# Projection phase reordered: gate projections for token groups 2 and 3 moved ahead of groups 0 and 1, index weights loaded twice, later rounds and their interleaving redrawn

A Trainium2 kernel in Tile, reviewed for correctness before it was run.

## The reference

~~~python
import jax, jax.numpy as jnp
from jax import lax
import numpy as np
D_MODEL = 1024
BATCH = 1
SEQ = 2048
DEPTH = 1
HEAD_DIM = 64
RWKV_HEADS = 8
RWKV_WIDTH = RWKV_HEADS * HEAD_DIM
DECAY_LORA = 32
AAA_LORA = 32
ATTN_HEADS = 8
ATTN_WIDTH = ATTN_HEADS * HEAD_DIM
MIX_WIDTH = RWKV_WIDTH + ATTN_WIDTH
Q_RANK = 256
KV_RANK = 128
IDX_HEADS = 4
IDX_DIM = 64
TOPK_MAX = 256
Q_BLOCK = 128
NORM_EPS = 1e-6
LN_EPS = 1e-5
GN_EPS = 64e-5
SHIFT_SIZES = [RWKV_WIDTH, RWKV_WIDTH, RWKV_WIDTH, DECAY_LORA, AAA_LORA]
SHIFT_COLS = sum(SHIFT_SIZES)
IN_SIZES = [SHIFT_COLS, RWKV_WIDTH, Q_RANK, KV_RANK, IDX_DIM, IDX_HEADS, ATTN_WIDTH]
IN_COLS = sum(IN_SIZES)
SHIFT_SPLITS = np.cumsum(SHIFT_SIZES)[:-1].tolist()
IN_SPLITS = np.cumsum(IN_SIZES)[:-1].tolist()
kernel_name = "hymba_rwkv7_dsa_hybrid"
def rmsnorm(x, g):
    xf = x.astype(jnp.float32)
    y = xf * lax.rsqrt(jnp.mean(xf * xf, axis=-1, keepdims=True) + NORM_EPS)
    return (y * g.astype(jnp.float32)).astype(x.dtype)
def layernorm(x, g, b):
    xf = x.astype(jnp.float32)
    mu = jnp.mean(xf, axis=-1, keepdims=True)
    var = jnp.mean(jnp.square(xf - mu), axis=-1, keepdims=True)
    y = (xf - mu) * lax.rsqrt(var + LN_EPS)
    return (y * g.astype(jnp.float32) + b.astype(jnp.float32)).astype(x.dtype)
def rwkv7_scan(r, decay, k, v, kk, a):
    B, T, H, D = r.shape
    tm = lambda t: jnp.moveaxis(t, 1, 0)
    def step(S, inp):
        r_t, w_t, k_t, v_t, kk_t, a_t = inp
        sa = jnp.einsum('bhij,bhj->bhi', S, -kk_t)
        S = (S * w_t[:, :, None, :]
             + sa[..., None] * (kk_t * a_t)[:, :, None, :]
             + v_t[..., None] * k_t[:, :, None, :])
        return S, jnp.einsum('bhij,bhj->bhi', S, r_t)
    S0 = jnp.zeros((B, H, D, D), jnp.float32)
    _, y = lax.scan(step, S0, (tm(r), tm(decay), tm(k), tm(v), tm(kk), tm(a)))
    return jnp.moveaxis(y, 0, 1)
def rwkv7_branch(p_shift, gate, mu_shift, w0, w_up, a0, a_up, k_k, k_a, r_k, gn_g, gn_b):
    B, T, _ = p_shift.shape
    f32 = jnp.float32
    prev = jnp.pad(p_shift, ((0, 0), (1, 0), (0, 0)))[:, :-1]
    xs = p_shift + (prev - p_shift) * mu_shift
    r, k, v, wd, ad = jnp.split(xs, SHIFT_SPLITS, axis=-1)
    wlog = -jax.nn.softplus(-(w0 + jnp.tanh(wd) @ w_up)) - 0.5
    decay = jnp.exp(-jnp.exp(wlog.astype(f32)))
    a = jax.nn.sigmoid((a0 + ad @ a_up).astype(f32))
    heads = lambda t: t.astype(f32).reshape(B, T, RWKV_HEADS, HEAD_DIM)
    r, k, v, a, decay = heads(r), heads(k), heads(v), heads(a), heads(decay)
    kk = k * k_k.astype(f32)
    kk = kk / jnp.maximum(jnp.sqrt(jnp.sum(kk * kk, axis=-1, keepdims=True)), 1e-12)
    k = k * (1.0 + (a - 1.0) * k_a.astype(f32))
    y = rwkv7_scan(r, decay, k, v, kk, a)
    mu = jnp.mean(y, axis=-1, keepdims=True)
    var = jnp.mean(jnp.square(y - mu), axis=-1, keepdims=True)
    y = (y - mu) * lax.rsqrt(var + GN_EPS) * gn_g.astype(f32) + gn_b.astype(f32)
    y = y + jnp.sum(r * k * r_k.astype(f32), axis=-1, keepdims=True) * v
    y = y.reshape(B, T, RWKV_WIDTH).astype(gate.dtype)
    return y * jax.nn.silu(gate)
def dsa_branch(q_down, kv_down, k_idx_raw, w_idx, gate, q_norm_g, kv_norm_g,
               w_uq, w_uk, w_uv, w_qidx, kidx_g, kidx_b):
    B, T, _ = q_down.shape
    f32 = jnp.float32
    c_q = rmsnorm(q_down, q_norm_g)
    c_kv = rmsnorm(kv_down, kv_norm_g)
    q = (c_q @ w_uq).reshape(B, T, ATTN_HEADS, HEAD_DIM)
    q_abs = jnp.einsum('bthd,hrd->bthr', q, w_uk) * (HEAD_DIM ** -0.5)
    q_idx = (c_q @ w_qidx).reshape(B, T, IDX_HEADS, IDX_DIM)
    k_idx = layernorm(k_idx_raw, kidx_g, kidx_b).astype(f32)
    w_i = w_idx * (IDX_HEADS ** -0.5)
    topk = min(TOPK_MAX, T // 4)
    nb = T // Q_BLOCK
    blocks = lambda t: jnp.moveaxis(t.reshape(B, nb, Q_BLOCK, *t.shape[2:]), 1, 0)
    key_pos = jnp.arange(T)
    def attend(args):
        qa, qi, wi, t0 = args
        q_pos = t0 + jnp.arange(Q_BLOCK)
        causal = key_pos[None, :] <= q_pos[:, None]
        logits = jnp.einsum('bqhd,bsd->bqhs', qi.astype(f32), k_idx)
        score = jnp.einsum('bqh,bqhs->bqs', wi.astype(f32), jax.nn.relu(logits))
        score = jnp.where(causal[None], score, -jnp.inf)
        _, idx = lax.top_k(score, topk)
        c_sel = jax.vmap(lambda c, i: c[i])(c_kv, idx).astype(f32)
        valid = idx <= q_pos[None, :, None]
        s = jnp.einsum('bqhr,bqkr->bhqk', qa.astype(f32), c_sel)
        s = jnp.where(valid[:, None], s, -jnp.inf)
        p = jax.nn.softmax(s, axis=-1)
        return jnp.einsum('bhqk,bqkr->bqhr', p, c_sel)
    o_lat = lax.map(attend, (blocks(q_abs), blocks(q_idx), blocks(w_i), jnp.arange(nb) * Q_BLOCK))
    o_lat = jnp.moveaxis(o_lat, 0, 1).reshape(B, T, ATTN_HEADS, KV_RANK).astype(gate.dtype)
    o = jnp.einsum('bthr,hrd->bthd', o_lat, w_uv).reshape(B, T, ATTN_WIDTH)
    return o * jax.nn.silu(gate)
def hybrid_layer(x, norm_g, w_in, mu_shift, w0, w_up, a0, a_up, k_k, k_a, r_k, gn_g, gn_b,
                 q_norm_g, kv_norm_g, w_uq, w_uk, w_uv, w_qidx, kidx_g, kidx_b, w_out):
    xn = rmsnorm(x, norm_g)
    p = xn @ w_in
    p_shift, g_rwkv, q_down, kv_down, k_idx_raw, w_idx, g_attn = jnp.split(p, IN_SPLITS, axis=-1)
    y_rwkv = rwkv7_branch(p_shift, g_rwkv, mu_shift, w0, w_up, a0, a_up, k_k, k_a, r_k, gn_g, gn_b)
    y_attn = dsa_branch(q_down, kv_down, k_idx_raw, w_idx, g_attn, q_norm_g, kv_norm_g,
                        w_uq, w_uk, w_uv, w_qidx, kidx_g, kidx_b)
    y = jnp.concatenate([y_rwkv, y_attn], axis=-1) @ w_out
    return x + y
def setup_inputs(seed: int = 0) -> dict:
    key = jax.random.key(seed)
    ks = jax.random.split(key, 24)
    L = DEPTH
    f32 = jnp.float32
    nrm = lambda k, shape, scale: scale * jax.random.normal(k, shape, f32)
    gain = lambda k, shape: 1.0 + 0.05 * jax.random.normal(k, shape, f32)
    hd = (L, RWKV_HEADS, HEAD_DIM)
    return {
        "x": nrm(ks[0], (BATCH, SEQ, D_MODEL), 1.0),
        "norm_g": gain(ks[1], (L, D_MODEL)),
        "w_in": nrm(ks[2], (L, D_MODEL, IN_COLS), D_MODEL ** -0.5),
        "mu_shift": jax.random.uniform(ks[3], (L, SHIFT_COLS), f32),
        "w0": jax.random.uniform(ks[4], (L, RWKV_WIDTH), f32, -2.0, 2.0),
        "w_up": nrm(ks[5], (L, DECAY_LORA, RWKV_WIDTH), 0.5 * DECAY_LORA ** -0.5),
        "a0": nrm(ks[6], (L, RWKV_WIDTH), 0.5),
        "a_up": nrm(ks[7], (L, AAA_LORA, RWKV_WIDTH), 0.5 * AAA_LORA ** -0.5),
        "k_k": 0.85 + 0.05 * jax.random.normal(ks[8], hd, f32),
        "k_a": gain(ks[9], hd),
        "r_k": nrm(ks[10], hd, 0.1),
        "gn_g": gain(ks[11], hd),
        "gn_b": nrm(ks[12], hd, 0.02),
        "q_norm_g": gain(ks[13], (L, Q_RANK)),
        "kv_norm_g": gain(ks[14], (L, KV_RANK)),
        "w_uq": nrm(ks[15], (L, Q_RANK, ATTN_WIDTH), Q_RANK ** -0.5),
        "w_uk": nrm(ks[16], (L, ATTN_HEADS, KV_RANK, HEAD_DIM), KV_RANK ** -0.5),
        "w_uv": nrm(ks[17], (L, ATTN_HEADS, KV_RANK, HEAD_DIM), KV_RANK ** -0.5),
        "w_qidx": nrm(ks[18], (L, Q_RANK, IDX_HEADS * IDX_DIM), Q_RANK ** -0.5),
        "kidx_g": gain(ks[19], (L, IDX_DIM)),
        "kidx_b": nrm(ks[20], (L, IDX_DIM), 0.02),
        "w_out": nrm(ks[21], (L, MIX_WIDTH, D_MODEL), MIX_WIDTH ** -0.5),
        "final_g": gain(ks[22], (D_MODEL,)),
    }
def reference(x, norm_g, w_in, mu_shift, w0, w_up, a0, a_up, k_k, k_a, r_k, gn_g, gn_b,
              q_norm_g, kv_norm_g, w_uq, w_uk, w_uv, w_qidx, kidx_g, kidx_b, w_out, final_g):
    for l in range(DEPTH):
        x = hybrid_layer(x, norm_g[l], w_in[l], mu_shift[l], w0[l], w_up[l], a0[l], a_up[l],
                         k_k[l], k_a[l], r_k[l], gn_g[l], gn_b[l], q_norm_g[l], kv_norm_g[l],
                         w_uq[l], w_uk[l], w_uv[l], w_qidx[l], kidx_g[l], kidx_b[l], w_out[l])
    return rmsnorm(x, final_g)
_drawn_inputs = setup_inputs
def setup_inputs(seed=0):
    import zlib
    import numpy as np
    out = dict(_drawn_inputs(seed))
    spreads = {}
    factors = {'k_k': 200.0,
     'gn_g': 9.408,
     'gn_b': 24.479,
     'q_norm_g': 6.994,
     'kv_norm_g': 8.0,
     'kidx_g': 7.665,
     'kidx_b': 8.0,
     'w_up': 2.828,
     'k_a': 2.845,
     'r_k': 2.78}
    for name, (base, spread) in spreads.items():
        noise = np.random.default_rng([zlib.crc32(name.encode()), seed]).standard_normal(out[name].shape)
        drawn = base * np.exp(spread * noise) if base else spread * noise
        out[name] = __import__('jax').numpy.asarray(drawn.astype(out[name].dtype))
    for name, factor in factors.items():
        out[name] = (out[name] * factor).astype(out[name].dtype)
    return out
~~~

## The kernel before

This version passed the check below.

Parts that the change does not touch are left out, as marked.

~~~python
from contextlib import ExitStack, contextmanager
import concourse.bass as bass
import concourse.tile as tile
from concourse import mybir
from concourse._compat import with_exitstack
F32 = mybir.dt.float32
F32R = mybir.dt.float32r
BF16 = mybir.dt.bfloat16
I32 = mybir.dt.int32
U16 = mybir.dt.uint16
F16 = mybir.dt.float16
AF = mybir.ActivationFunctionType
OP = mybir.AluOpType
AX = mybir.AxisListType
PSUM = bass.MemoryType.PSUM
T = 2048
D = 1024
NB = 16
NG = 4
KD = 8
HD = 64
NP = 4
TOPK = 256.0
BIG = 2.0 ** 100
STEPS = 12
LOW = -3.0e38
DEC = 0.6065306597126334
C_R, C_K, C_V, C_WD, C_GR, C_QD, C_KV, C_KI, C_WI, C_GA = (
    0, 512, 1024, 1536, 1600, 2112, 2368, 2496, 2560, 2564)
@with_exitstack
def kernel_body(ctx: ExitStack, tc: tile.TileContext, x, norm_g, w_in, mu_shift, w0, w_up, a0, a_up,
# ... lines 32 to 34 left out
    V, S, G, PE = nc.vector, nc.scalar, nc.gpsimd, nc.tensor
# ... lines 36 to 40 left out
    consts = ctx.enter_context(tc.tile_pool(name="consts", bufs=1))
    def const(shape, dt, name):
        return consts.tile(shape, dt, name=name, tag=name)
# ... lines 44 to 117 left out
    def pools(stack, name, side):
        return (stack.enter_context(tc.tile_pool(name=name, bufs=1, side=side, reuse_waits="tile")),
                stack.enter_context(tc.tile_pool(name=name + "p", bufs=1, side=side, space=PSUM, reuse_waits="tile")))
    with ExitStack() as left, ExitStack() as right:
        env = dict(locals())
        with ExitStack() as sl:
            env["ps_"], env["pss"] = pools(sl, "pS", "left")
            with ExitStack() as sr:
                env["pa"], env["ps"] = pools(sr, "pX", "right")
                phase_as(env)
            sr = ExitStack()
            env["pr"], env["psr"] = pools(sr, "pR", "right")
            phase_r(env)
            sr.close()
        env["pa"], env["ps"] = pools(left, "pT", "left")
        with later(2):
            behind = phase_t(env)
        env["pa"], env["ps"] = pools(right, "pW", "right")
        V.tensor_reduce(any_bad, bad, axis=AX.X, op=OP.max)
        rows = env["ps"].tile([128, 512], F32, name="rows", tag="po", bufs=3)
        PE.matmul(rows[0:1, 0:1], any_bad, ones1, start=True, stop=True)
        V.tensor_scalar(flag, rows[0:1, 0:1], 0.5, None, op0=OP.is_gt)
        with later(3):
            phase_w(env, behind)
    redo = nc.values_load(flag, min_val=0, max_val=1)
    with tc.If(redo > 0):
        again(env)
    if dbg:
        for n in dbg:
            v = locals().get(n)
            for i, t in enumerate(v if isinstance(v, list) else [v]):
                if t is None:
                    continue
                if t.dtype == F32R:
                    t = f32(t)
                o = nc.dram_tensor(f"dbg_{n}_{i}", list(t.shape), t.dtype, kind="ExternalOutput").ap()
# ... lines 154 to 157 left out
def picker(e, tls, KI, wi_a, wi_s, fast, spare=None):
# ... lines 159 to 179 left out
    def queries(j):
# ... lines 181 to 187 left out
        for hp in range(2):
            pq = e.pss.tile([128, 2, 256], F32, name=nm("lg"), tag="lg", bufs=2)
            for h in range(2):
                for k in range(2):
                    wh = wqh[:, k, 2 * hp + h].rearrange("p a b -> p (a b)")
                    wl = wql[:, k, 2 * hp + h].rearrange("p a b -> p (a b)")
                    PE.matmul(pq[:, h], wh, cq[0][:, k], start=k == 0, stop=False)
                    PE.matmul(pq[:, h], wh, cq[1][:, k], start=False, stop=False)
                    PE.matmul(pq[:, h], wl, cq[0][:, k], start=False, stop=k == 1)
            sl = slice(2 * hp, 2 * hp + 2)
            S.activation(qh[:, sl], pq, AF.Copy)
            V.tensor_tensor(ql[:, sl], pq, f32(qh)[:, sl], op=OP.subtract)
        return qh, ql
    def scores(b, qh, ql):
# ... lines 202 to 204 left out
        for c0 in range(0, n, 512):
            w = min(512, n - c0)
            wp = max(w, 256)
            for h in range(4):
                lg = e.pss.tile([128, 512], F32, name=nm("lg"), tag="lg", bufs=2)
                PE.matmul(lg[:, :wp], qh[:, h, q0:q0 + 128], KI[:, c0:c0 + wp], start=True, stop=False)
                PE.matmul(lg[:, :wp], ql[:, h, q0:q0 + 128], KI[:, c0:c0 + wp], start=False, stop=True)
                rl = tls([128, 512], F32, "rl", 2)
                S.activation(rl[:, :w], lg[:, :w], AF.Relu, scale=wi_a[:, b, h:h + 1])
# ... lines 214 to 231 left out
    def quick(b, xs, on_act):
        n = (b + 1) * 128
        TE = G if on_act else V
# ... lines 235 to 301 left out
    def exact(b, xs, on_act):
# ... lines 303 to 359 left out
        V.memset(col(42), 0.0)
        for i, c0 in enumerate(range(0, n, 512)):
            w = min(512, n - c0)
            xc = xs[:, c0:c0 + w]
# ... lines 364 to 374 left out
    def choose(js):
        for j in js:
            qh, ql = queries(j)
            for b in (2 * j, 2 * j + 1):
                xs = scores(b, qh, ql)
                with e.later():
                    (quick if fast else exact)(b, xs, e.on_act(b))
                yield
# ... lines 383 to 387 left out
def again(env):
    e = NS(env)
    with ExitStack() as st:
        e.ps_, e.pss = e.pools(st, "pS", "left")
        def tls(shape, dt, tag, bufs=1):
            return e.ps_.tile(shape, dt, name=e.nm(tag), tag=tag, bufs=bufs)
        KI = tls([128, T], F32R, "KI")
        e.G.dma_start(KI, e.d_ki)
        wi = tls([128, 2, NB, 4], F32, "wi")
        e.dma(wi, e.d_wi)
        setup, choose = picker(e, tls, KI, wi[:, 0], wi[:, 1], False)
        setup()
        for _ in choose(range(7, 0, -1)):
            pass
    with ExitStack() as st:
        env["pa"], env["ps"] = e.pools(st, "pT", "left")
        phase_t(env)
    with ExitStack() as st:
        env["pa"], env["ps"] = e.pools(st, "pW", "right")
        phase_w(env)
def phase_as(env):
# ... lines 409 to 412 left out
    def tl(shape, dt, tag, bufs=1):
        return pa.tile(shape, dt, name=nm(tag), tag=tag, bufs=bufs)
    def pst(shape, tag, bufs=1):
        return ps.tile(shape, F32, name=nm(tag), tag=tag, bufs=bufs)
    def t2(dt=F32):
        return tl([128, 512], dt, "t2", 6)
    def tls(shape, dt, tag, bufs=1):
        return e.ps_.tile(shape, dt, name=nm(tag), tag=tag, bufs=bufs)
    gb = tl([128, D], F32, "gb")
    dma(gb, bass.AP(tensor=e.norm_g.tensor, offset=e.norm_g.offset, ap=[[0, 128], [1, D]]))
    KI = tls([128, T], F32R, "KI")
# ... lines 424 to 426 left out
    def spare(b):
        if b not in spares:
            spares[b] = tl([128, D], F32, "xt", 2)
        return spares[b]
# ... lines 431 to 434 left out
    def lora_weights():
# ... lines 436 to 441 left out
        V.tensor_tensor(w2s[64:128], raw[64:128], f32(w2s)[64:128], op=OP.subtract)
    def load_w(cols, pad=False, raw=None):
        if raw is None:
            raw = tl([128, KD, 128], F32, "wraw", 1)
        src = e.w_in[0].rearrange("(k p) c -> p k c", p=128)
# ... lines 447 to 455 left out
    XH, XL = {}, {}
    def x_group(g):
        xh = tl([128, KD, 512], F32R, "xh", 2)
        xl = tl([128, KD, 512], F32R, "xl", 2)
# ... lines 460 to 480 left out
    def x_again(g):
# ... lines 482 to 484 left out
        G.dma_start(XL[g], e.d_x[g - 2][1])
    def proj(w, g):
        wh, wl = w
        pm = pst([128, 512], "pm", 3)
        for k in range(KD):
            PE.matmul(pm, wh[:, k], XH[g][:, k], start=k == 0, stop=False)
            PE.matmul(pm, wh[:, k], XL[g][:, k], start=False, stop=False)
            PE.matmul(pm, wl[:, k], XH[g][:, k], start=False, stop=k == KD - 1)
        return pm
    def shift(pm, blk, mu, om):
# ... lines 495 to 501 left out
    def row_rsqrt(sqs, ncol, scale, eps, floor=None):
        sm = pst([128, 512], "sm", 1)
        rhs = e.ones1 if ncol == 1 else e.ones2
        for tb in range(4):
            for i, sq in enumerate(sqs):
                PE.matmul(sm[:, tb * ncol:(tb + 1) * ncol], sq[:, tb * 128:(tb + 1) * 128], rhs,
                          start=i == 0, stop=i == len(sqs) - 1)
        ss = tl([128, 16], F32, "ss", 2)
        n = 4 * ncol
        if floor is None:
            V.tensor_scalar(ss[:, :n], sm[:, :n], scale, eps, op0=OP.mult, op1=OP.add)
        else:
# ... lines 514 to 517 left out
    def row_spread(rs, ncol):
# ... lines 519 to 522 left out
            V.tensor_copy(rx.rearrange("p (a b) -> p a b", b=w), rs[:, :8, None].to_broadcast([128, 8, w]))
        for tb in range(4):
            src = rs[:, tb:tb + 1].to_broadcast([128, 128]) if ncol == 1 else rx[:, tb * 128:tb * 128 + 128]
            PE.transpose(pb[:, tb * 128:(tb + 1) * 128], src, ident)
        return pb
    def split(t, h, l):
        S.activation(h, t, AF.Copy)
        V.tensor_tensor(l, t, f32(h), op=OP.subtract)
    def split_store(t, dst, sl):
        h = t2(F32R)
        l = t2(F32R)
        split(t, h, l)
        dma(dst[0][sl], f32(h))
        dma(dst[1][sl], f32(l))
    uq = {}
    def query_weights():
        raw = tls([128, 2, 512], F32, "eq", 1)
        dma(raw, e.w_uq[0].rearrange("(k p) c -> p k c", p=128))
        for i in range(2):
            uq[i] = tls([128, 2, 512], F32R, "x16", 2)
        S.activation(uq[0], raw, AF.Copy, scale=0.125)
        V.scalar_tensor_tensor(uq[1], raw, 0.125, f32(uq[0]), op0=OP.mult, op1=OP.subtract)
    def index_proj(g, ws):
        t = t2()
        S.activation(t[0:68], proj(ws[0], g)[0:68], AF.Copy)
        qr, sqs = [], []
        for j in range(2):
            pm = proj(ws[1 + j], g)
            qr.append(t2())
            S.activation(qr[j], pm, AF.Copy)
        return t, qr
    def index_group(g, t, qr):
        sqs = []
        for j in range(2):
            sqs.append(t2())
            S.activation(sqs[j], qr[j], AF.Square)
        rsq = row_rsqrt(sqs, 1, 1.0 / 256, 1e-6)
        pt = pst([128, 4, 64], "tr", 2)
        for k in range(4):
            PE.transpose(pt[:, k], t[0:64, k * 128:(k + 1) * 128], ident[0:64, 0:64])
        kn = t2().rearrange("p (a b c) -> p a b c", a=4, b=2)
        st = tl([128, 4, 6], F32, "bst", 2)
        mv = tl([128, 4, 2], F32, "bmv", 2)
        rs = tl([128, 4], F32, "brs", 2)
        for k in range(4):
            V.bn_stats(st[:, k], pt[:, k])
            V.bn_aggr(mv[:, k], st[:, k])
        ve = tl([128, 4], F32, "bve", 2)
        V.tensor_scalar(ve, mv[:, :, 1], 1e-5, None, op0=OP.add)
        rpow(rs, ve)
        for k in range(4):
            V.tensor_scalar(kn[:, k], pt[:, k][:, None, :].to_broadcast([128, 2, 64]),
                            mv[:, k, 0:1], rs[:, k:k + 1], op0=OP.subtract, op1=OP.mult)
        pk = pst([128, 512], "tr", 2)
        for k in range(4):
            PE.transpose(pk[:, k * 128:(k + 1) * 128], kn[:, k].rearrange("p a b -> p (a b)"), ident)
        kf = t2()
        V.tensor_scalar(kf, pk, e.kig, e.kib, op0=OP.mult, op1=OP.add)
        sl = slice(g * 512, g * 512 + 512)
        S.activation(KI[:, sl], kf, AF.Copy)
        V.tensor_tensor(KI[64:128, sl], kf[64:128], f32(KI)[64:128, sl], op=OP.subtract)
        pt = pst([128, 4, 4], "sm", 1)
        for k in range(4):
            PE.transpose(pt[:, k], t[64:68, k * 128:(k + 1) * 128], ident[64:68, 64:68])
        S.activation(wi_a[:, 4 * g:4 * g + 4], pt, AF.Abs, scale=0.5)
        S.activation(wi_s[:, 4 * g:4 * g + 4], pt, AF.Sign)
        pb = row_spread(rsq, 1)
        ch = tls([128, 2, 512], F32R, "qh")
        cl = tls([128, 2, 512], F32R, "ql")
        for j in range(2):
            V.scalar_tensor_tensor(qr[j], qr[j], e.qgc[:, j:j + 1], pb, op0=OP.mult, op1=OP.mult)
            split(qr[j], ch[:, j], cl[:, j])
        dma(e.d_cq[0][:, :, sl], f32(ch))
        dma(e.d_cq[1][:, :, sl], f32(cl))
        for p in range(NP):
            pq = pst([128, 512], "pm", 3)
            cs = slice(p * 128, p * 128 + 128)
            for j in range(2):
                PE.matmul(pq, uq[0][:, j, cs], ch[:, j], start=j == 0, stop=False)
                PE.matmul(pq, uq[0][:, j, cs], cl[:, j], start=False, stop=False)
                PE.matmul(pq, uq[1][:, j, cs], ch[:, j], start=False, stop=j == 1)
            split_store(pq, e.d_q, (slice(None), p, sl))
    def lora(pm, g):
        xs = shift(pm, 12, e.mu_w, e.om_w)
        for r0 in (0, 64):
            S.activation(xs[r0:r0 + 32], xs[r0:r0 + 32], AF.Tanh)
        wh = tl([128, 512], F32R, "lh", 1)
        wl = tl([128, 512], F32R, "ll", 1)
        S.activation(wh, xs, AF.Copy)
        V.tensor_tensor(wl, xs, f32(wh), op=OP.subtract)
        def part(p, which, bias, dst):
            def finish():
                pl = pst([128, 512], "tr", 2)
                sl = slice(p * 128, p * 128 + 128)
                PE.matmul(pl, w2s[:, which, sl], wh, start=True, stop=False)
                PE.matmul(pl, w2s[:, which, sl], wl, start=False, stop=True)
                at = t2()
                S.activation(at, pl, AF.Sigmoid, bias=bias[:, p:p + 1])
                dma(dst[p][:, g * 512:g * 512 + 512], at)
            return finish
        return [part(p, *x) for p in range(NP) for x in ((1, e.a0c, e.d_a), (0, e.w0c, e.d_sw))]
    ukv = {}
    def latent_weights():
        raw = tl([128, KD, 128], F32, "wraw", 1).rearrange("p a b -> p (a b)").rearrange("p (a b) -> p a b", a=2)
        dma(raw[:, 0].rearrange("p (h d) -> p h d", h=8), e.w_uk[0].rearrange("h r d -> r h d"))
        dma(raw[:, 1].rearrange("p (h d) -> p h d", h=8), e.w_uv[0].rearrange("h r d -> r h d"))
        for i, n in enumerate(("wh", "wl")):
            ukv[i] = tl([128, KD, 128], F32R, n, 3).rearrange("p a b -> p (a b)").rearrange("p (a b) -> p a b", a=2)
        split(raw, ukv[0], ukv[1])
    def latent(pm, g):
        t = t2()
        S.activation(t, pm, AF.Copy)
        sq = t2()
        S.activation(sq, t, AF.Square)
        rs = row_rsqrt([sq], 1, 1.0 / 128, 1e-6)
        parts = []
        wh, wl = ukv[0], ukv[1]
        def norm():
            pb = row_spread(rs, 1)
            V.scalar_tensor_tensor(t, t, e.kvgc, pb, op0=OP.mult, op1=OP.mult)
            parts.extend((t2(F32R), t2(F32R)))
            split(t, *parts)
        def keys_of(p):
            def job():
                h, l = parts
                pk = pst([128, 512], "tr", 2)
                ws = slice(p * 128, p * 128 + 128)
                PE.matmul(pk, wh[:, 0, ws], h, start=True, stop=False)
                PE.matmul(pk, wh[:, 0, ws], l, start=False, stop=False)
                PE.matmul(pk, wl[:, 0, ws], h, start=False, stop=True)
                split_store(pk, e.d_kt, (slice(None), p, slice(g * 512, g * 512 + 512)))
            return job
        def values_of(k):
            def job():
                h, l = parts
                pv = pst([128, 512], "tr", 2)
                ts = slice(k * 128, k * 128 + 128)
                PE.matmul(pv, h[:, ts], wh[:, 1], start=True, stop=False)
                PE.matmul(pv, l[:, ts], wh[:, 1], start=False, stop=False)
                PE.matmul(pv, h[:, ts], wl[:, 1], start=False, stop=True)
                v = t2()
                V.tensor_copy(v, pv)
                dma(e.d_vt[:, 4 * g + k], v.rearrange("p (a b) -> p a b", a=NP))
            return job
        return [norm] + [f(i) for i in range(4) for f in (keys_of, values_of)]
    def keys(p):
        def job(pm, g):
            gsl = slice(g * 512, g * 512 + 512)
            ks = shift(pm, 4 + p, e.mu_r[:, 4 + p:5 + p], e.om_r[:, 4 + p:5 + p])
            dma(e.d_k[p][:, gsl], ks)
            sq = t2()
            S.activation(sq, ks, AF.Square, scale=e.kkc[:, p:p + 1])
            rs = row_rsqrt([sq], 2, None, None, floor=1e-24)
            def finish():
                pb = row_spread(rs, 2)
                kk = t2()
                V.scalar_tensor_tensor(kk, ks, e.kkc[:, p:p + 1], pb, op0=OP.mult, op1=OP.mult)
                dma(e.d_kk[p][:, gsl], kk)
            return finish
        return job
    def shifted(p, blk, dst):
        def job(pm, g):
            xs = shift(pm, blk + p, e.mu_r[:, blk + p:blk + p + 1], e.om_r[:, blk + p:blk + p + 1])
            dma(dst[p][:, g * 512:g * 512 + 512], xs)
        return job
    def gate(p, dst):
        def job(pm, g):
            sg = t2()
            S.activation(sg, pm, AF.Silu)
            dma(dst[p][:, g * 512:g * 512 + 512], sg)
        return job
    jobs = dict(kv=([(0, C_KV, 128)], latent), lora=([(0, C_WD, 64), (64, C_WD, 64)], lora))
    for p in range(NP):
        c = p * 128
        jobs.update({f"r{p}": ([(0, C_R + c, 128)], shifted(p, 0, e.d_r)), f"gr{p}": ([(0, C_GR + c, 128)], gate(p, e.d_gr)),
                     f"k{p}": ([(0, C_K + c, 128)], keys(p)), f"v{p}": ([(0, C_V + c, 128)], shifted(p, 8, e.d_v)),
                     f"ga{p}": ([(0, C_GA + c, 128)], gate(p, e.d_ga))})
    def visit(gs, rounds, nxt=()):
        late = []
        for i, names in enumerate(rounds):
            some = [(load_w(jobs[n][0]), jobs[n][1]) for n in names.split()]
            if "kv" in names.split():
                latent_weights()
            for gi, g in enumerate(gs):
                for w, job in some:
                    pm = proj(w, g)
                    for _ in range(2):
                        if late:
                            late.pop(0)()
                    f = job(pm, g)
                    if f:
                        late += f if isinstance(f, list) else [f]
                if i == len(rounds) - 1:
                    while late:
                        late.pop(0)()
                    if nxt:
                        x_again(nxt[gi])
            yield
    def index_weights():
        raws = tls([128, 2, KD, 128], F32, "xm", 1)
        ws = [load_w([(0, C_KI, 64), (64, C_WI, 4)], pad=True)]
        if not hasattr(e, "kig"):
            e.__dict__.update(e.vectors())
            env.update(e.__dict__)
        return ws + [load_w([(0, C_QD + j * 128, 128)], raw=raws[:, j]) for j in range(2)]
    def mix(*gens):
        while next(gens[0], gens) is not gens:
            for x in gens[1:]:
                next(x, None)
    order = (2, 3, 0, 1)
    x_group(2)
    ws = index_weights()
    query_weights()
    x_group(3)
    for i, g in enumerate(order):
        t, qr = index_proj(g, ws)
        index_group(g, t, qr)
        if i < 2:
            x_group(order[i + 2])
    lora_weights()
    stored = dma(e.d_ki, f32(KI))
    with tc.issue_after(stored.ins):
        dma(e.d_wo, e.w_out[0].rearrange("(m p) d -> p m d", p=128))
    dma(e.d_wi, wi)
    setup_s()
    shares = choose((7, 6, 5, 4, 3, 1, 2))
    for _ in range(2):
        next(shares)
    mix(visit((0, 1), ["r0 gr0 k0", "lora v0 ga0", "kv r1", "gr1 k1", "v1 ga1", "r2 gr2", "k2 v2", "ga2 r3", "gr3 k3",
                       "v3 ga3"], (2, 3)), shares)
    mix(visit((2, 3), ["r0 gr0 k0", "lora v0 ga0", "kv r1", "gr1 k1", "v1 ga1", "r2 gr2", "k2 v2", "ga2 r3 gr3",
                       "k3 v3 ga3"]), shares)
    for _ in shares:
        pass
def phase_r(env):
    e = NS(env)
    nc, tc, pa, ps, dma, V, S, G, PE, f32, rpow, nm, ident = (
        e.nc, e.tc, e.pr, e.psr, e.dma, e.V, e.S, e.G, e.PE, e.f32, e.rpow, e.nm, e.ident)
    C = 64
    NC = 4
    W = 2 * C
    NU = 2 * NC
    HALF = (slice(0, 64), slice(64, 128))
    Q = [slice(32 * q, 32 * q + 32) for q in range(4)]
    ORDER = mybir.DependencyInfo(mybir.DependencyClass.NoSync, mybir.DependencyReason.DATA)
    def tl(shape, dt, tag, bufs=1):
        return pa.tile(shape, dt, name=nm(tag), tag=tag, bufs=bufs)
    def pst(shape, tag, bufs=1):
        return ps.tile(shape, F32, name=nm(tag), tag=tag, bufs=bufs)
    restart = tl([128, NC, C], F32, "restart")
    V.memset(restart, 1.0)
    V.memset(restart[:, :, 0:1], 0.0)
    mask = tl([128, 2, 2, C], F32, "mask")
    V.memset(mask, 1.0)
    for i in range(2):
        V.memset(mask[HALF[i], i, 0], -1.0)
        V.memset(mask[64 * i:64 * i + 32, i, 0, 32:64], 1.0)
        for hs in HALF:
            for m, op in ((0, OP.is_gt), (1, OP.is_ge)):
                G.affine_select(mask[hs, i, m], mask[hs, i, m], pattern=[[1, C]], base=0, channel_multiplier=-1,
                                compare_op=op, fill=0.0)
    hsum = tl([128, 2, 64], F32, "hsum")
    V.memset(hsum, 0.0)
    for h in range(2):
        V.memset(hsum[HALF[h], h], 1.0)
    SB = []
    for j in range(2):
        SB.append(tl([128, 2, 2, 2, 64], F32, f"S{j}"))
        G.memset(SB[j], 0.0)
    fl = lambda t: t.rearrange("p a b -> p (a b)")
    def prep(tq, i, eC, scaled_after):
        sl = slice(tq * W, tq * W + W)
        u = NS(dict(ps=(i, 2 + i), sl=sl, i=i))
        ld = tl([128, 5, NC, C], F32, "ld", 2)
        u.vt = tl([128, 2, C + W], F32, "vt", 4)
        dma(ld.rearrange("p q (g o) c -> p q g (o c)", g=2),
            e.d_rw.rearrange("p q (g i) t -> p q g i t", i=2)[:, :, :, i, sl])
        v = e.d_v4.rearrange("p (g i) t -> p g i t", i=2)[:, :, i]
        if tq:
            dma(u.vt, v[:, :, tq * W - C:tq * W + W])
        else:
            dma(u.vt[:, :, C:], v[:, :, sl])
        if not tq:
            G.memset(u.vt[:, :, 0:C], 0.0)
        sw, kk, a, r, k = (ld[:, n] for n in range(5))
        u.r = r
        half = [slice(2 * g, 2 * g + 2) for g in range(2)]
        L = tl([128, NC, C], F32, "L")
        V.tensor_tensor_scan(fl(L), fl(restart), fl(sw), 0.0, OP.mult, OP.add)
        eL = eLs[i]
        S.activation(eL[:, :, 1:], L, AF.Exp, scale=-DEC)
        S.activation(L, L, AF.Exp, scale=DEC)
        u.eC = eC[:, i]
        S.activation(u.eC, eL[:, :, C], AF.Copy)
        u.X = tl([128, NC, 2, C], F32, "X", 6)
        u.BK = tl([128, NC, 2, C], F32, "BK", 4)
        bp, kp = u.BK[:, :, i], u.BK[:, :, 1 - i]
        V.tensor_tensor(bp, kk, a, op=OP.mult)
        ka = tl([128, NC, C], F32, "ka")
        for p, hf in zip(u.ps, half):
            V.tensor_scalar(ka[:, hf], a[:, hf], e.kac[:, p:p + 1], e.oka[:, p:p + 1], op0=OP.mult, op1=OP.add)
        V.tensor_tensor(k, k, ka, op=OP.mult)
        V.tensor_tensor(kp, k, L, op=OP.mult)
        V.tensor_tensor(bp, bp, L, op=OP.mult)
        V.tensor_tensor(u.X[:, :, 0], kk, eL[:, :, 0:C], op=OP.mult)
        V.tensor_tensor(u.X[:, :, 1], r, eL[:, :, 1:], op=OP.mult)
        u.E = tl([128, 2, NC, 2 * C], F32, "E", 6)
        mk = mask[:, i].rearrange("p a b -> p (a b)")[:, None, :].to_broadcast([128, NC, 2 * C])
        pe = [pst([128, NC, 2 * C], "rp", 2) for h in range(2)]
        for c in range(NC):
            for h in range(2):
                PE.matmul(pe[h][:, c], u.BK[HALF[h], c].rearrange("p a b -> p (a b)"),
# ... lines 835 to 843 left out
        bk = u.BK.rearrange("p c a b -> p c (a b)")
        with tc.issue_after(scaled_after):
            G.tensor_tensor(bk, bk, u.eC[:, :, None].to_broadcast([128, NC, 2 * C]), op=OP.mult)
        return u
# ... lines 848 to 863 left out
    def systems(us):
        du = e.dram([2, 2, NU, 32, 32], F32, nm("du"))
        A = tl([128, 32, 32], F32, "A")
        for i, u in enumerate(us):
            for k in range(2):
                ps_ = slice(64 * i + k * 32, 64 * i + k * 32 + 32)
# ... lines 870 to 874 left out
    def inverse(A):
# ... lines 876 to 887 left out
        TT = tl([128, NU, 32], F32, "TT", 2)
        for i in range(2):
            for k in range(2):
                dma(TT[Q[2 * i + k]], dx[i, k].rearrange("u s t -> s u t"))
        return TT, m_.ins
    def chain(us, TT, eC, y, n, o):
        j = (2 * n + o) % 2
        S0, S1 = SB[j], SB[1 - j]
        slots = [(i, g, h) for g in range(2) for h in range(2) for i in range(2)]
        def read(plane, pr):
            first = {}
            for g, i in ((0, 0), (0, 1), (1, 0), (1, 1)):
                m = PE.matmul(pr[HALF[i], g], us[i].X[:, 2 * g + o, plane], fl(S0[:, i, g]),
                              start=i not in first, stop=False, skip_group_check=True)
                if i in first:
                    tc.add_manual_dep(m.ins, first[i].ins.name, ORDER, reason="first of its half")
                else:
                    first[i] = m
            for i, g, h in slots:
                rows = slice(0, 128) if plane else HALF[1 - i]
                m = PE.matmul(pr[HALF[i], g, HALF[h]], us[i].E[rows, h, 2 * g + o, plane * C:plane * C + C],
                              us[i].SV[rows, 2 * g + o, HALF[h]], start=False, stop=True, skip_group_check=True)
                tc.add_manual_dep(m.ins, first[i].ins.name, ORDER, reason="first of its half")
            return pr
        def solve(k):
            for i, g, h in slots:
                r = Q[2 * i + k]
                PE.matmul(pz[r, g, HALF[h]], TT[r, h * NC + 2 * g + o], R[r, g, HALF[h]], start=True, stop=True,
                          skip_group_check=True)
            for i, u in enumerate(us):
                r = Q[2 * i + k]
                S.activation(u.SV[r, o::2], pz[r], AF.Copy, scale=-1.0)
        R = tl([128, 2, 128], F32, "R")
        both = pst([128, 2, 2, 128], "ch", 1)
        pr, pz = read(0, both[:, 0]), both[:, 1]
        S.activation(R, pr, AF.Copy)
        SP = tl([128, 2, 2, 64], F32, "SP")
# ... lines 925 to 929 left out
        for i, g, h in slots:
            c = 2 * g + o
            PE.matmul(pr[Q[2 * i + 1], g, HALF[h]], us[i].E[Q[2 * i], h, c, 32:64], us[i].SV[Q[2 * i], c, HALF[h]],
                      start=False, stop=True, skip_group_check=True)
        for i in range(2):
            S.activation(R[Q[2 * i + 1]], pr[Q[2 * i + 1]], AF.Copy)
        solve(1)
        pS = pst([128, 2, 2, 64], "ch", 1)
        for i, g, h in slots:
            PE.matmul(pS[HALF[h], i, g], us[i].BT[:, 2 * g + o, HALF[h]], us[i].SV[:, 2 * g + o, HALF[h]],
# ... lines 940 to 942 left out
        S.activation(y[:, o::2], read(1, pst([128, 2, 128], "rp", 2)), AF.Copy)
        return m.ins
    def tail_norm(y):
        yv = y.rearrange("t c (h i) -> t (c h) i", h=2)
# ... lines 947 to 956 left out
        V.tensor_tensor(yv, yv, bc(st[:, 2]), op=OP.mult)
        return m.ins
    def tail_out(us, y):
        pt = pst([128, NC, 2, C], "ch", 1)
        for c in range(NC):
            PE.transpose(pt[:, c].rearrange("p a b -> p (a b)"), y[:, c], ident)
        for i, u in enumerate(us):
            yo = tl([128, 2, W], F32, "yo", 2)
            gr = tl([128, 2, W], F32, "gr", 2)
            dma(gr, e.d_gr4.rearrange("p (g i) t -> p g i t", i=2)[:, :, u.i, u.sl])
            for g, p in enumerate(u.ps):
                S.activation(yo[:, g].rearrange("p (a b) -> p a b", a=2), pt[:, 2 * g:2 * g + 2, i], AF.Identity,
                             scale=e.gng[:, p:p + 1], bias=e.gnb[:, p:p + 1])
# ... lines 970 to 976 left out
    N = T // W
    def behind(ins):
        return tc.issue_after(ins) if ins else ExitStack()
    def begin(n):
        return NS(dict(n=n, eC=tl([128, 2, NC], F32, "eC", 4), us=[]))
    batch = {}
    first = G.memset(eLs[0][:, :, 0:1], 1.0).ins
    with e.later():
        for n in range(2):
            batch[n] = b = begin(n)
# ... lines 987 to 994 left out
    for n in range(N):
        b = batch.pop(n)
        new = batch[n + 2] = begin(n + 2) if n + 2 < N else None
        nx = batch.get(n + 1)
        with e.later():
            if nx:
                nx.TT, first = inverse(nx.A)
            if b0:
                with behind(first):
                    tail_norm(y0)
            if new:
                with behind(state):
                    new.us.append(prep(n + 2, 0, new.eC, first))
        y = tl([128, NC, 128], F32, "y", 2)
        state = chain(b.us, b.TT, b.eC, y, n, 0)
        with e.later():
            if nx:
                for u in nx.us:
                    prep2(u)
            if new:
                with behind(state):
                    new.us.append(prep(n + 2, 1, new.eC, first))
                new.A = systems(new.us)
        state = chain(b.us, b.TT, b.eC, y, n, 1)
        with e.later():
            if b0:
                tail_out(b0.us, y0)
        y0, b0 = y, b
    with e.later():
        tail_norm(y0)
        tail_out(b0.us, y0)
def phase_t(env):
# ... lines 1027 to 1029 left out
    C = 512
    HALF = (slice(0, 64), slice(64, 128))
    def tl(shape, dt, tag, bufs=1):
        return pa.tile(shape, dt, name=nm(tag), tag=tag, bufs=bufs)
    def pst(shape, tag, bufs=1):
        return ps.tile(shape, F32, name=nm(tag), tag=tag, bufs=bufs)
# ... lines 1036 to 1041 left out
    KT, VT, Q, MK, GA = {}, {}, {}, {}, {}
    def chunk_in(p, c):
        cs = slice(c * C, c * C + C)
        k = tl([128, 2, C], F32R, "kt", 4)
        for i in range(2):
            dma(f32(k)[HALF[i]], e.d_kt[i][:, p, cs].rearrange("(h d) t -> d h t", h=2))
        v = tl([128, 4, 128], F32, "vt", 5)
        dma(v, e.d_vt[:, 4 * c:4 * c + 4, p])
# ... lines 1050 to 1057 left out
    def load(p, b):
# ... lines 1059 to 1064 left out
        ga = GA[p, b] = tl([128, 128], F32, "ga", 5)
        return dma(ga, e.d_ga[p][:, b * 128:b * 128 + 128]).ins
    def scores(p, b, out):
        n = (b + 1) * 128
# ... lines 1069 to 1073 left out
        sums = tl([128, 2], F32, "sums", 3)
        for nt, c0 in enumerate(range(0, n, C)):
            w = min(C, n - c0)
            wp = max(w, 256)
            k = KT[p, nt]
            for h in range(2):
                pS = pst([128, C], "s", 2)
                PE.matmul(pS[:, :wp], qh[:, h, qs], k[:, h, :wp], start=True, stop=False)
                PE.matmul(pS[:, :wp], ql[:, h, qs], k[:, h, :wp], start=False, stop=True)
                V.tensor_tensor_reduce(out=rows[h][:, c0:c0 + w], in0=pS[:, :w], in1=mk[:, c0:c0 + w],
                                       scale=1.0, scalar=LOW, op0=OP.add, op1=OP.max,
# ... lines 1085 to 1087 left out
        for h in range(2):
            V.tensor_reduce(mx[:, h, 4:5], mx[:, h, :nt], axis=AX.X, op=OP.max, negate=True)
            marks[p, b] = S.activation(rows[h][:, :n], rows[h][:, :n], AF.Exp, bias=mx[:, h, 4:5],
                                       accum_out=sums[:, h:h + 1]).ins
        out.extend((rows, sums))
    def attend(p, b, rows, sums):
# ... lines 1094 to 1135 left out
    load(*units[0])
    for i, u in enumerate(units + [None]):
        out = []
        ready, stores = stores, []
        if i + 1 < len(units):
            with tc.issue_after(load(*units[i + 1])):
                for x in ready:
                    dma(*x)
# ... lines 1144 to 1147 left out
        if last:
            parts.append(attend(*last))
        while parts:
            parts = [g for g in parts if next(g, parts) is not parts]
        last = (*u, *out) if u else None
    for x in stores:
        dma(*x)
    at = {b: i for i, (p, b) in enumerate(units) if p == NP - 1}
    return {b: marks[units[at[b] + 4]] for b in at if at[b] + 4 < len(units)}
def phase_w(env, behind={}):
# ... lines 1158 to 1160 left out
    def tl(shape, dt, tag, bufs=1):
        return pa.tile(shape, dt, name=nm(tag), tag=tag, bufs=bufs)
    def pst(shape, tag, bufs=1):
        return ps.tile(shape, F32, name=nm(tag), tag=tag, bufs=bufs)
# ... lines 1165 to 1172 left out
    for tb in range(NB):
# ... lines 1174 to 1177 left out
        dma(yr, e.d_y[:, :, ts])
        with tc.issue_after(behind[tb]) if tb in behind else ExitStack():
            S.activation(yh, yr, AF.Copy)
        V.tensor_tensor(yl, yr, f32(yh), op=OP.subtract)
# ... lines 1182 to 1184 left out
        for hf in range(2):
            ds = slice(hf * 512, hf * 512 + 512)
            po = pst([128, 512], "po", 3)
            for m in range(8):
                PE.matmul(po, yh[:, m], wh[:, m, ds], start=m == 0, stop=False)
                PE.matmul(po, yh[:, m], wl[:, m, ds], start=False, stop=False)
            for m in range(8):
                PE.matmul(po, yl[:, m], wh[:, m, ds], start=False, stop=m == 7)
            V.tensor_tensor(xr[:, ds], po, xr[:, ds], op=OP.add)
            S.activation(po, xr[:, ds], AF.Square, accum_out=st[:, hf:hf + 1])
# ... lines 1195 to 1199 left out
_INS = ['x', 'norm_g', 'w_in', 'mu_shift', 'w0', 'w_up', 'a0', 'a_up', 'k_k', 'k_a', 'r_k', 'gn_g', 'gn_b',
        'q_norm_g', 'kv_norm_g', 'w_uq', 'w_uk', 'w_uv', 'w_qidx', 'kidx_g', 'kidx_b', 'w_out', 'final_g']
_OUTS = [((1, 2048, 1024), 'float32')]
def kernel(**inputs):
# ... lines 1204 to 1207 left out
    from concourse.bass_utils import run_bass_kernel_spmd as _run
    nc = _bacc.Bacc("TRN2", target_bir_lowering=False, num_devices=1)
    arrays, args = {}, []
    for name in _INS:
        a = _np.ascontiguousarray(inputs[name])
        arrays[f"in_{name}_dram"] = a
        args.append(nc.dram_tensor(f"in_{name}_dram", a.shape, _mybir.dt.from_np(a.dtype), kind="ExternalInput").ap())
    for i, (shape, dtype) in enumerate(_OUTS):
        dt = _mybir.dt.from_np(_np.dtype(dtype))
        args.append(nc.dram_tensor(f"out_{i}_dram", shape, dt, kind="ExternalOutput").ap())
    with _tile.TileContext(nc, schedule_with_timeline_sim=True) as tc:
        kernel_body(tc, *args)
    r = _run(nc, [arrays], core_ids=[0])
    return r.results[0]["out_0_dram"]
~~~

## The change

Groups 2 and 3 already sit in SBUF while their index projections run, so their eight gate projections are computed there instead of after a later reload. The index weights are then fetched again for groups 0 and 1, and the second visit shrinks to seven rounds without gates. An ordering edge keeps the second group's index projection behind the first group's last query matmul on TensorE. The block-selection shares are spread over the remaining rounds with chosen skips.

~~~diff
--- before.py
+++ after.py
@@ -599,10 +599,11 @@
             cs = slice(p * 128, p * 128 + 128)
             for j in range(2):
                 PE.matmul(pq, uq[0][:, j, cs], ch[:, j], start=j == 0, stop=False)
                 PE.matmul(pq, uq[0][:, j, cs], cl[:, j], start=False, stop=False)
-                PE.matmul(pq, uq[1][:, j, cs], ch[:, j], start=False, stop=j == 1)
+                m = PE.matmul(pq, uq[1][:, j, cs], ch[:, j], start=False, stop=j == 1)
             split_store(pq, e.d_q, (slice(None), p, sl))
+        return m.ins
     def lora(pm, g):
         xs = shift(pm, 12, e.mu_w, e.om_w)
         for r0 in (0, 64):
             S.activation(xs[r0:r0 + 32], xs[r0:r0 + 32], AF.Tanh)
@@ -724,22 +725,35 @@
         if not hasattr(e, "kig"):
             e.__dict__.update(e.vectors())
             env.update(e.__dict__)
         return ws + [load_w([(0, C_QD + j * 128, 128)], raw=raws[:, j]) for j in range(2)]
-    def mix(*gens):
-        while next(gens[0], gens) is not gens:
-            for x in gens[1:]:
-                next(x, None)
+    def mix(main, other, skip):
+        for i, _ in enumerate(main):
+            if i not in skip:
+                next(other, None)
+    def gates(gs, rounds):
+        for names in rounds:
+            some = [(load_w(jobs[n][0]), jobs[n][1]) for n in names.split()]
+            for g in gs:
+                for w, job in some:
+                    job(proj(w, g), g)
     order = (2, 3, 0, 1)
     x_group(2)
     ws = index_weights()
     query_weights()
     x_group(3)
-    for i, g in enumerate(order):
+    m = None
+    for g in order[:2]:
+        with tc.issue_after(m) if m else ExitStack():
+            t, qr = index_proj(g, ws)
+        m = index_group(g, t, qr)
+    gates(order[:2], ["gr0 ga0 gr1", "ga1 gr2", "ga2 gr3 ga3"])
+    ws = index_weights()
+    for g in order[2:]:
+        x_group(g)
+    for g in order[2:]:
         t, qr = index_proj(g, ws)
         index_group(g, t, qr)
-        if i < 2:
-            x_group(order[i + 2])
     lora_weights()
     stored = dma(e.d_ki, f32(KI))
     with tc.issue_after(stored.ins):
         dma(e.d_wo, e.w_out[0].rearrange("(m p) d -> p m d", p=128))
@@ -748,11 +762,10 @@
     shares = choose((7, 6, 5, 4, 3, 1, 2))
     for _ in range(2):
         next(shares)
     mix(visit((0, 1), ["r0 gr0 k0", "lora v0 ga0", "kv r1", "gr1 k1", "v1 ga1", "r2 gr2", "k2 v2", "ga2 r3", "gr3 k3",
-                       "v3 ga3"], (2, 3)), shares)
-    mix(visit((2, 3), ["r0 gr0 k0", "lora v0 ga0", "kv r1", "gr1 k1", "v1 ga1", "r2 gr2", "k2 v2", "ga2 r3 gr3",
-                       "k3 v3 ga3"]), shares)
+                       "v3 ga3"], (2, 3)), shares, (3, 6))
+    mix(visit((2, 3), ["r0 k0", "lora v0 r1", "kv r2", "r3 v1", "v2 v3", "k1 k2", "k3"]), shares, (2, 4, 6))
     for _ in shares:
         pass
 def phase_r(env):
     e = NS(env)
~~~

## The check

The check is the build for the chip, then a run in the instruction-level simulator with its race detector on. The run must end, and the outputs must be finite and agree with the reference within bounds. The ways it can end:

A. it passes
B. a data race: two accesses to the same memory (SBUF, PSUM or DRAM) that nothing orders, a PSUM bank conflict among them
C. a semaphore race: a wait that different increments can meet, or an increment or clear that is not ordered with a wait and can change what the wait sees
D. deadlock or hang: instructions wait on each other for ever, whether the build finds the cycle, the simulator stops, or the run times out
E. NaN or inf turns up in an output or on the way
F. wrong values: finite, but they differ from the reference by more than the check allows
G. a read of memory that was never written or still holds another tile's data, or an access out of bounds
H. the build refuses the kernel: no space, an operand or instruction that the hardware rules do not allow, or a check of the builder such as low-precision accumulation
I. the chip stops the program with an error

## The review, before the run

The change adds no tag, buffer count or pool, so SBUF and PSUM space is unchanged. The risks are slot cycles, missing coverage, and a tile used after its slot moves on.

**Coverage.** `gates(order[:2], ["gr0 ga0 gr1", "ga1 gr2", "ga2 gr3 ga3"])` names all eight gates for groups 2 and 3. The first visit still covers everything for groups 0 and 1. The second visit names r0-3, k0-3, v0-3, lora and kv, with nothing lost or repeated. The gate stores go to separate 512-column ranges.

**XH and XL, two slots each.** Groups 2 and 3 stay resident through `gates`, and `x_group(0)` and `x_group(1)` come after it in code. Every reader that must release a slot therefore precedes its next writer. `x_again` is untouched and still reloads groups 2 and 3.

**Weights `wh`/`wl`, three slots.** Gate rounds take 3, 2 and 3, and the reloaded index weights take 3. In each case the previous readers are earlier in code. The second visit's "kv r2" takes two plus one for `latent_weights`. That third slot stays held while latent jobs wait in `late`, so a later three-weight round could have closed a cycle.

Counting `late` settles this:
- Six lora parts remain entering "kv r2".
- That round pops eight entries and adds 18, leaving 16.
- "r3 v1" pops eight, and so does "v2 v3", leaving zero.

Only two-weight rounds run while `ukv` is held, so its slot blocks nobody.

**Lora tiles `lh`/`ll`, one slot.** When group 3's lora is emitted, two of group 2's parts are still queued. They need one `t2` tile each and follow directly, before any other `t2` request. Only group 3's `xs` is pinned, so they can run first and free the slot. The old "lora v0 ga0" round gave the same count.

**`t2`, six slots.** The worst stretch holds `t` of group 3 plus the `h` and `l` of group 2. A job adds two temporaries and a shift adds its output. No key job runs there now, so pressure is below that of the unchanged first visit.

**The new edge.** `m` is the last query matmul of group 2's `index_group`. `with tc.issue_after(m) if m else ExitStack()` orders only TensorE work of group 3's `index_proj` behind it. Nothing that `m` needs comes from that later block, because its `pm` and `t2` tiles are requested afterwards. The first pass has `m = None`.

**Second `index_weights()`.** The `xm` staging tile has one slot, and its first readers were the earlier weight splits. `setup_s()` and the selection come later. The `kig` test skips rebuilding the vectors. `uq` keeps its two `x16` slots until the last `index_group`, and nothing in the gate rounds requests `x16`.

**Shares.** Seven `js` give 14 yields. Two run first, the first visit gives 10−2=8 and the second 7−3=4, which makes 14. The final loop drains the generator anyway.

**Carry between groups.** `shift` needs the last column of the previous group. Shifted jobs still run in group order 0, 1, 2, 3, and gates use no shift. The carry's storage is not shown, but each block is still visited in sequence.

**PSUM and numerics.** Each projection opens with `start=k == 0` and closes with the last `wl` matmul, in its own `pm` tile. That is the rule on the Trainium skill's "PSUM — Partial Sum Buffer" page for opening an accumulation group. The arithmetic is unchanged, and the moved gates use the original split tiles rather than reloaded copies. Index results do not depend on the new order, since `KI`, `wi_a`, `wi_s` and `d_cq` are sliced by group.

**DRAM.** `d_x`, `d_gr`, `d_ga` and `d_cq` keep their writers before their readers in code, with Tile's tracked waits between them.

The place that deserves least trust is the second visit's slot use around "lora v0 r1" and "kv r2", where deferred jobs outlive their round. The counts above close it.

A 91%, B 1%, C 1%, D 4%, E 0.5%, F 1%, G 1%, H 0.5%, I 0%

Forecast: A.

## The result

The version passed the check.

## An earlier try

An earlier version of this change deadlocked:

~~~text
DeadlockException: Deadlock detected!
Tile m1_1220_7047 (needed by I-7048, InstTensorCopy from kernel.py::496) is waiting for a slot of tag 'm1' of pool 'pX' (bufs=1); all of that tag's slots are held by m1_1177_6808.
Tile wraw_1257_7229 (needed by I-7230, InstDMACopy from kernel.py::450) is waiting for a slot of tag 'wraw' of pool 'pX' (bufs=1); all of that tag's slots are held by wraw_1254_7223.
Tile rs_1170_6764 (needed by I-6765, InstTensorTensor from kernel.py::109) is waiting for a slot of tag 'rs' of pool 'pX' (bufs=2); all of that tag's slots are held by rs_1125_6541, rs_1149_6652.
Tile wh_1255_7225 (needed by I-7227, InstActivation from kernel.py::453) is waiting for a slot of tag 'wh' of pool 'pX' (bufs=3); all of that tag's slots are held by wh_1097_6395, wh_1209_6995, wh_1212_7001.
Tile t2_1176_6803 (needed by I-6805, InstTensorTensor from kernel.py::530) is waiting for a slot of tag 't2' of pool 'pX' (bufs=6); all of that tag's slots are held by t2_1121_6530, t2_1145_6639, t2_1152_6685, t2_1153_6686, t2_1166_6751, t2_1175_6802.
[cut]
~~~

From that version to this one:

~~~diff
--- before.py
+++ after.py
@@ -758,19 +758,19 @@
     with tc.issue_after(stored.ins):
         dma(e.d_wo, e.w_out[0].rearrange("(m p) d -> p m d", p=128))
     dma(e.d_wi, wi)
     setup_s()
     shares = choose((7, 6, 5, 4, 3, 1, 2))
     for _ in range(2):
         next(shares)
     mix(visit((0, 1), ["r0 gr0 k0", "lora v0 ga0", "kv r1", "gr1 k1", "v1 ga1", "r2 gr2", "k2 v2", "ga2 r3", "gr3 k3",
                        "v3 ga3"], (2, 3)), shares, (3, 6))
-    mix(visit((2, 3), ["r0 k0", "lora v0", "kv r1", "k1 v1", "r2 k2", "v2 r3", "k3 v3"]), shares, (2, 4, 6))
+    mix(visit((2, 3), ["r0 k0", "lora v0 r1", "kv r2", "r3 v1", "v2 v3", "k1 k2", "k3"]), shares, (2, 4, 6))
     for _ in shares:
         pass
 def phase_r(env):
     e = NS(env)
     nc, tc, pa, ps, dma, V, S, G, PE, f32, rpow, nm, ident = (
         e.nc, e.tc, e.pr, e.psr, e.dma, e.V, e.S, e.G, e.PE, e.f32, e.rpow, e.nm, e.ident)
     C = 64
     NC = 4
     W = 2 * C
~~~

## Which parts matter

Each of these was run through the same check:

- the change without its part at lines 603 to 605 (from `PE.matmul(pq, uq[1][:, j, cs], ch[:, j], start=False, stop=j == 1)`) of the kernel before: passed the check
- the change without its part at lines 737 to 741 (from `for i, g in enumerate(order):`) of the kernel before: produced NaN or inf ("NonfiniteError: d_ga_62 has 16384 nan elements, 100%")

## Why

**The earlier try names the risk.** It differs from the passing version in one line only, the round list of the second visit, and it deadlocked at build. The tile numbers can be counted from `wh_1097`, taken as `latent_weights`' own tile. The count takes two numbers per `shift`, three per `load_w` and four from a projection's value to its `rs`; every printed number up to 1177 then falls into place. The later ones lie past the tiles of the share drawn after the round "k1 v1", whose count is not printed.

- kv of group 3 gives t=1121 and rs=1125.
- k1 of group 2 gives ks=1145 and rs=1149.
- v1 of group 2 pops `norm`, whose h and l are 1152 and 1153.
- k1 of group 3 gives ks=1166 and rs=1170.
- v1 of group 3 pops `keys_of(2)` of group 2, with h=1175 and l=1176, then takes m1=1177.

In code order the holders 1121, 1145, 1152, 1153, 1166 and 1175 come first, and the waiter 1176 follows. The statements that would release them come later still. Group 2's remaining latent jobs and group 3's `norm` are popped in the round "r2 k2". The `finish` of each k1 stands behind all of group 3's latent jobs.

Five tiles were therefore pinned, and `split_store` needs two more at once: seven against six slots of `t2`. Tile hands out slots of one tag in code order, so the later jobs' own `t2` tiles could not go first. The waits on m1 and wh, and the next wraw, follow from that jam. `rs_1170` also waits for a release that sits in those later jobs.

**What the passing list changes.** "lora v0 r1" has three jobs per group, so four more entries leave `late`, and "kv r2" starts with 6 instead of 10. "kv r2" leaves 16, "r3 v1" leaves 8, "v2 v3" leaves 0. Only then come "k1 k2" and "k3".

While latent work is queued, no `ks` is pinned. The peak at `keys_of` is t, h and l plus two temporaries, five of six. `rs` holds at most the two latent results, and a key's `finish` is popped before the next key's `rs` is asked for. The unchanged first visit reaches exactly six, first at group 0's `keys_of(3)`: t, two parts, one `ks` and the two of `split_store`.

Which half was needed, the third job in the lora round or the late keys, is not settled. Neither was run alone.

**Coverage of the gates.** The second visit no longer names any gate, so `gates(order[:2], ["gr0 ga0 gr1", "ga1 gr2", "ga2 gr3 ga3"])` is the only writer of these columns for groups 2 and 3. Leaving out that part of the loop produced "d_ga_62 has 16384 nan elements, 100%". That count is one [128, 128] `ga` load from memory never written. Dropping a single name from the list should end the same way; not run.

**The order edge.** Leaving out `m = PE.matmul(...)` and `return m.ins` makes `m` None, so no edge is added, and that version passed. The edge shapes the schedule; the result does not depend on it.

**Resident inputs and weights.** `gates` reads `XH[2]` and `XH[3]` before `x_group(g)` for groups 0 and 1 asks for the two `xh` slots. The index weights are loaded again because the gate rounds take all three `wh` slots. Keeping the old `ws` across the gate rounds would pin all three; not run.

**Shares.** Two, then 10−2, then 7−3 make 14 yields, and the last loop drains any rest. The body of `shift` and part of `load_w` are left out, so their inner tiles are inferred from the printed numbers.

## On a chip

No chip run is shown. The moved gates still pass through ScalarE's `Silu`, and the Trainium skill's page "ScalarE: Activation LUTs" says each table is generated only to a per-function error budget; whether the simulator reproduces those tables is not shown. The speed gained by the new order is likewise open.

## The review in hindsight

The forecast was right. The deciding step was the count of `late`: "That round pops eight entries and adds 18, leaving 16", then zero after "v2 v3", joined with "No key job runs there now". The earlier try failed where both differed: ten entries instead of six before the kv round, and key jobs while latent jobs were queued.

There are two real gaps. The count was used to clear the weight slots, while the tighter tag `t2` got a short paragraph that names the tiles but does not add them up against six. That "pressure is below that of the unchanged first visit" is true, but that visit stands at exactly six of six, so the comparison gives less comfort than it suggests. The tag `rs`, with two slots and held from `row_rsqrt` until a deferred `norm` or `finish`, was never counted, although it is among the waiters of the earlier try. Its holders could be read from `latent` and `keys`, though its slot count stands only in the tool message.

The reading of the order edge was sound: it found nothing that could close a cycle, and the run without the edge shows the result does not need it.

## What to carry to other kernels

When jobs leave work in a deferred queue, re-time the queue whenever a round loses or gains a job: here one job fewer per group in one round left four more entries in the queue. For every tag a deferred job holds, add the pinned tiles to what the next popped job needs at once, and compare with the slot count. When work moves from one pass to another, list every output range against its one remaining writer; the range left without one came back as NaN in the simulator, which fills unwritten memory that way.
